# A change to a kernel

A Trainium2 kernel in raw Bass. Each change is traced through the code before it is run; then its result is given, and at the end why.

## The inputs

From the reference program:

~~~python
D_MODEL = 1024
BATCH = 1
SEQ = 512
DEPTH = 1
CHUNK = 64
CONV_WIDTH = D_MODEL // 2
CONV_GROUPS = 8
CONV_K = 3
ATTN_HEADS = 8
HEAD_DIM = 64
ATTN_WIDTH = ATTN_HEADS * HEAD_DIM
N_BRANCH = 2
Q_BLOCK = 128
FFN_HIDDEN = 2816
FFN_CONV_K = 3
EPS = 1e-6
IN_SPLITS = (CONV_WIDTH, CONV_WIDTH, CONV_WIDTH, ATTN_WIDTH, ATTN_WIDTH, ATTN_WIDTH, ATTN_HEADS, N_BRANCH * D_MODEL)
IN_WIDTH = sum(IN_SPLITS)
DEPTH_2 = 2
N_META = 16
N_MIXERS = 2
EXPAND = 2
D_INNER = EXPAND * D_MODEL
RMS_EPS = 1e-6
N_RWKV_LAYERS = (DEPTH_2 + 1) // 2
N_MLA_LAYERS = DEPTH_2 // 2
RWKV_HEAD = 64
RWKV_HEADS = D_INNER // RWKV_HEAD
DECAY_LORA = 64
AAA_LORA = 64
RWKV_WIDTHS = (D_INNER, D_INNER, D_INNER, D_INNER, DECAY_LORA, AAA_LORA)
N_LERP = len(RWKV_WIDTHS)
RWKV_IN = sum(RWKV_WIDTHS)
GN_EPS = 64e-5
MLA_HEADS = 16
QK_NOPE = 128
QK_ROPE = 64
V_HEAD = 128
Q_LORA = 512
KV_LORA = 256
MLA_IN = Q_LORA + KV_LORA + QK_ROPE + D_INNER
ROPE_THETA = 10000.0
_drawn_inputs = setup_inputs
def setup_inputs(seed=0):
    out = dict(first_inputs(seed))
    for name, value in second_inputs(seed + 1).items():
        if name != "x":
            out[name + "_2"] = value
    return out
def setup_inputs(seed=0):
    import zlib
    import numpy as np
    out = dict(_drawn_inputs(seed))
    spreads = {}
    factors = {'b_gate': 5.887,
     'rwkv_k_k_2': 3.159,
     'rwkv_ln_w_2': 3.003,
     'mla_q_norm_2': 5.014,
     'mla_kv_norm_2': 3.589,
     'rwkv_ln_b_2': 3.854}
    for name, (base, spread) in spreads.items():
        noise = np.random.default_rng([zlib.crc32(name.encode()), seed]).standard_normal(out[name].shape)
        drawn = base * np.exp(spread * noise) if base else spread * noise
        out[name] = __import__('jax').numpy.asarray(drawn.astype(out[name].dtype))
    for name, factor in factors.items():
        out[name] = (out[name] * factor).astype(out[name].dtype)
    return out
~~~

## The kernel

This version passes the check below. Parts that the changes do not touch are left out, as marked.

~~~python
import itertools
import math
from contextlib import ExitStack
import numpy as np
import concourse.bass as bass
from concourse import mybir
F32 = mybir.dt.float32
F32R = mybir.dt.float32r
BF16 = mybir.dt.bfloat16
ALU = mybir.AluOpType
ACT = mybir.ActivationFunctionType
AX_X = mybir.AxisListType.X
AX_XY = mybir.AxisListType.XY
P = 128
D = 1024
KD = D // P
# ... lines 17 to 19 left out
T2 = T1 + N_META
# ... lines 21 to 26 left out
HALVES2 = [(0, T2 // 2), (T2 // 2, T2 // 2)]
# ... lines 28 to 39 left out
ROWS = [
    [("cf0", 44), ("cf1", 44), ("w0", 16), ("a0", 16), ("qn", 4), ("kvn", 2)],
    [("cf2", 44), ("mu", 48), ("g_mix", 8), ("g_ffn", 8), ("g_f", 8), ("cm", 12)],
    [("k_k", 16), ("k_a", 16), ("r_k", 16), ("ln_w", 16), ("ln_b", 16), ("b_gate", 16), ("pre", 16), ("post", 16)],
# ... lines 44 to 50 left out
ROWS_USED = [sum(n for _, n in rows) for rows in ROWS]
UNITS = {}
# ... lines 53 to 57 left out
def program(nc, io, out):
    with ExitStack() as base:
        def sb(name, shape, dt=F32, stack=base):
            return stack.enter_context(nc.sbuf_tensor(name, shape, dt))
# ... lines 62 to 64 left out
        def region(kb):
            at = [int((kb + PARTS_KB) * 1024)]
            def put(name, shape, dt=F32):
                size = 4
                for n in shape[1:]:
                    size *= n
                with ExitStack() as room:
                    if at[0]:
                        room.enter_context(nc.sbuf_tensor(f"below_{name}", [P, at[0] // 4], F32))
                    buf = room.enter_context(nc.sbuf_tensor(name, shape, dt))
# ... lines 75 to 78 left out
        ps = base.enter_context(nc.psum_tensor("ps", [P, 8, 512], F32))
        ident = sb("ident", [P, P])
        ones = sb("ones", [P, P])
# ... lines 82 to 98 left out
        unit_done = sem("unit_done")
        def prm(name, j=0, n=1):
            return params[:, COL[name] + j:COL[name] + j + n]
        def prm_at(name, j):
            return params[:, bass.ds(j + COL[name], 1)]
        def load_unit(sp, u, s, src, first=False):
            if not first:
                sp.wait_ge(split_ready, u - 1)
            _, k, n = src.shape
# ... lines 108 to 110 left out
        def split_unit(pool, u, s, width=1024, first=False):
            pool.wait_ge(landed[s], landings(u, s))
            if not first:
                pool.wait_ge(unit_done, u - 1)
# ... lines 115 to 123 left out
        def product(dst, w, x, start, stop):
            nc.tensor.matmul(dst, w[0], x[0], start=start, stop=False)
            nc.tensor.matmul(dst, w[0], x[1], start=False, stop=False)
            return nc.tensor.matmul(dst, w[1], x[0], start=False, stop=stop)
        def wcols(w, c0, k=KD, n=P):
            return w.rearrange("(k p) n -> p k n", p=P)[:, 0:k, c0:c0 + n]
        def wcols_at(w, c, n=P):
            return w.rearrange("(k p) n -> p k n", p=P)[:, :, bass.ds(c, n)]
        sq_ready = sem("sq_ready")
        sq_summed = sem("sq_summed")
        ln_ready = sem("ln_ready")
        rs_ready = sem("rs_ready")
        y_ready = sem("y_ready")
        y_hi_ready = sem("y_hi_ready")
        y_lo_ready = sem("y_lo_ready")
        act_hi_ready = sem("act_hi_ready")
        even_lo_ready, odd_lo_ready = sem("even_lo_ready"), sem("odd_lo_ready")
        tiles_before = [0]
        norms_before = [0]
        class Norm:
            def __init__(self, x, tiles, halves, width, gain, bank, kb, slots=2, r=None):
                n = norms_before[0]
                put = region(kb)
                self.sq = put(f"norm{n}_sq", [P, 2, T2])
                self.r = r or put(f"norm{n}_r", [P, T2])
                self.ln = put(f"norm{n}_ln", [P, T2])
                self.y = put(f"norm{n}_y", [P, slots, T2]) if slots else None
                self.x, self.tiles, self.halves, self.gain, self.bank = x, tiles, halves, gain, bank
                self.cols = halves[-1][0] + halves[-1][1]
                self.width = width
                self.t0, self.n0 = tiles_before[0], norms_before[0]
                tiles_before[0] += tiles
                norms_before[0] += 1
            def act(self, act, wait_x):
                for j in range(self.tiles):
# ... lines 159 to 165 stand in the diff
                src = ps[:, self.bank, 0:self.cols] if len(self.halves) == 1 else \
                    ps[:, self.bank:self.bank + 2, 0:self.halves[0][1]]
                dst = self.ln[:, 0:self.cols] if len(self.halves) == 1 else \
                    self.ln[:, 0:self.cols].rearrange("p (a b) -> p a b", a=2)
                nc.scalar.activation(dst, src, ACT.Ln, scale=1.0 / self.width, bias=eps_col[:, 0:1]).then_inc(ln_ready, 1)
                act.wait_ge(ln_ready, self.n0 + 1)
                nc.scalar.activation(self.r[:, 0:self.cols], self.ln[:, 0:self.cols], ACT.Exp,
                                     scale=-0.5).then_inc(rs_ready, 1)
            def pe_tile(self, pe, j):
                pe.wait_ge(sq_ready, self.t0 + j + 1)
                for h, (at, n) in enumerate(self.halves):
                    mm = nc.tensor.matmul(ps[:, self.bank + h, 0:n], ones[:], self.sq[:, j % 2, at:at + n],
                                          start=(j == 0), stop=(j == self.tiles - 1))
                mm.then_inc(sq_summed, 1)
            def pe(self, pe):
                for j in range(self.tiles):
                    self.pe_tile(pe, j)
            def dve(self, dve, hi=None, lo=None, y=None):
                dve.wait_ge(rs_ready, self.n0 + 1)
                for j in range(self.tiles):
                    self.dve_tile(dve, j, hi, lo, y)
                if hi:
                    dve.wait_ge(y_lo_ready, hi_before[0])
            def dve_tile(self, dve, j, hi=None, lo=None, y=None):
                dst = y(j) if y else self.y[:, j % 2, 0:self.cols]
                nc.vector.scalar_tensor_tensor(out=dst, in0=self.x(j), scalar=self.gain(j),
                                               in1=self.r[:, 0:self.cols], op0=ALU.mult,
                                               op1=ALU.mult).then_inc(y_ready, 1)
                dve.wait_ge(y_ready, self.t0 + j + 1)
                if hi:
                    nc.vector.tensor_copy(hi(j), dst).then_inc(y_hi_ready, 1)
                    hi_before[0] += 1
                    dve.wait_ge(y_hi_ready, hi_before[0])
                    nc.vector.tensor_tensor(lo(j), dst, hi(j).bitcast(F32), ALU.subtract).then_inc(y_lo_ready, 1)
            def dve_parts(self, dve, hi, lo):
# ... lines 201 to 203 left out
                for j in range(self.tiles):
                    if j >= 4 and j % 2:
                        dve.wait_ge(odd_lo_ready, (self.p0 + j - 4) // 2 + 1)
                    nc.vector.scalar_tensor_tensor(out=self.y[:, j % 4, 0:self.cols], in0=self.x(j), scalar=self.gain(j),
                                                   in1=self.r[:, 0:self.cols], op0=ALU.mult, op1=ALU.mult).then_inc(y_ready, 1)
                    if j % 2:
                        dve.wait_ge(y_ready, self.t0 + j)
                        dve.wait_ge(act_hi_ready, self.p0 + j)
                        nc.vector.tensor_tensor(lo(j - 1), self.y[:, (j - 1) % 4, 0:self.cols], hi(j - 1).bitcast(F32),
                                                ALU.subtract).then_inc(even_lo_ready, 1)
                dve.wait_ge(even_lo_ready, (self.p0 + self.tiles) // 2)
            def act_parts(self, act, hi, p0):
                for j in range(self.tiles):
                    act.wait_ge(y_ready, self.t0 + j + 1)
                    nc.scalar.activation(hi(j), self.y[:, j % 4, 0:self.cols], ACT.Copy).then_inc(act_hi_ready, 1)
            def pool_parts(self, pool, hi, lo, p0):
                for j in range(1, self.tiles, 2):
                    pool.wait_ge(act_hi_ready, p0 + j + 1)
                    pool.wait_ge(y_ready, self.t0 + j + 1)
                    nc.gpsimd.tensor_tensor(lo(j), self.y[:, j % 4, 0:self.cols], hi(j).bitcast(F32),
# ... lines 224 to 255 left out
        x_rows = put("x_rows", [P, QB, D])
        x_sq = put("x_sq", [P, D])
        p_rows = put("p_rows", [P, 3, P])
        x_diag = put("x_diag", [P, QB + 1, P])
        meta_rows = put("meta_rows", [N_META, D])
# ... lines 261 to 276 left out
        norm_ffn = Norm(lambda j: xT[:, j, 0:T1], KD, HALVES1, D, lambda j: prm("g_ffn", j), 6, 8, slots=0)
        put = region(0)
        norm_ffn.sq = put("ffn_sq", [P, KD, T1])
# ... lines 280 to 318 left out
        CB, CC, CIN, QC, KC, VC, FC_, GC = 0, 512, 1024, 1536, 2048, 2560, 3072, 3080
        F_ROW = 64
        FROWS = slice(F_ROW, F_ROW + HEADS1)
        IN_UNITS = [("f", 0, 0), ("q", 0, 0), ("k", 0, 0), ("conv", 0, 0)] + [("v", j, 0) for j in range(4)] + [("conv", 0, 1)]
        FIRST_FILL = len(IN_UNITS)
        FILL_KINDS = [
            [[("conv", 0, 2)], [("conv", 1, 0), ("conv", 1, 1)], [("conv", 1, 2), ("conv", 2, 0)], [("q", 1, 0), ("k", 1, 0), ("conv", 2, 1)]],
            [[("conv", 2, 2)], [("conv", 3, 0), ("conv", 3, 1)], [("conv", 3, 2), ("gate", 0, 0)], [("q", 2, 0), ("k", 2, 0), ("gate", 1, 0)]],
            [[("gate", 2, 0)], [("gate", 3, 0), ("gate", 4, 0)], [("gate", 5, 0), ("gate", 6, 0)], [("q", 3, 0), ("k", 3, 0), ("gate", 7, 0)]],
            [[("gate", 8, 0)], [("gate", 9, 0), ("gate", 10, 0)], [("gate", 11, 0), ("gate", 12, 0)],
             [("gate", 13, 0), ("gate", 14, 0), ("gate", 15, 0)]],
        ]
        STEP_FILLS = {}
        for _i in range(4):
            for _b in range(QB):
                STEP_FILLS[_i, _b] = range(len(IN_UNITS), len(IN_UNITS) + len(FILL_KINDS[_i][_b]))
                IN_UNITS += FILL_KINDS[_i][_b]
        U_OUT, U_O, U_UP, U_DOWN = (UNITS[n][0] for n in ("out", "o", "up", "down"))
        assert len(IN_UNITS) == U_OUT
        USES = [sum(1 for n in range(u) if n % 2 == u % 2 and IN_UNITS[n][0] != "v") for u in range(U_OUT)]
        free = [sem(f"free{s}") for s in range(2)]
        x_step = sem("x_step")
        h_mm, h_hi_ev, h_lo_ev = sem("h_mm"), sem("h_hi_ev"), sem("h_lo_ev")
        f_step, v_out, c_step, cz_hi, qk_act = (sem(n) for n in ("f_step", "v_out", "c_step", "cz_hi", "qk_act"))
        a_scores, a_max, a_exp, a_norm = (sem(n) for n in ("a_scores", "a_max", "a_exp", "a_norm"))
        a_turned, a_pt, a_pv = sem("a_turned"), sem("a_pt"), sem("a_pv")
        at_h, at_l = sem("at_h"), sem("at_l")
        m_step = sem("m_step")
        x1_done = sem("x1_done")
        f_added, u_added, v_added = sem("f_added"), sem("u_added"), sem("v_added")
        up_w2, taps, up_gate, up_step, up_hi, up_lo = (sem(n) for n in ("up_w2", "taps", "up_gate", "up_step", "up_hi", "up_lo"))
        x2_mm, x2_done, e_sq, e_sum, e_r = (sem(n) for n in ("x2_mm", "x2_done", "e_sq", "e_sum", "e_r"))
        cst2, s_meta, meta_step = sem("cst2"), sem("s_meta"), sem("meta_step")
        s_h, lo_used, lora_ev = sem("s_h"), sem("lo_used"), sem("lora_ev")
        dx_ready, mx_done = sem("dx_ready"), sem("mx_done")
# ... lines 354 to 359 stand in the diff
        X_MEAN, X_ROOT, X_SCALE = QB + 2, QB + 3, QB + 3
        P_TURNED, P_COPIED, P_SCALED = 3, 6, 7
        ZEROED = 11
        IDENT, CAUSAL, HEADS, PADDED = (ZEROED + n for n in (1, 2, 6, 11))
        CONSTANTS = 3 + 6 + 4 + 1 + 24 + 2
        own1 = [slice(HD1 * e, HD1 * e + HD1) for e in range(2)]
        def in_src(u):
            kind, j, part = IN_UNITS[u]
            if kind == "v":
                return w_in.rearrange("(k p) n -> p k n", p=P)[:, 2 * j:2 * j + 2, VC:VC + 512]
            at = {"f": FC_ - F_ROW, "q": QC + P * j, "k": KC + P * j, "conv": [CC, CIN, CB][part] + P * j, "gate": GC + P * j}[kind]
            return wcols(w_in, at)
        def load_out(sp, m):
            u = U_OUT + m
            s = u % 2
            sp.wait_ge(split_ready, u - 1)
            dst = raw[s][:, 0:1024].rearrange("p (k n) -> p k n", k=KD)
            sp.dma_start(dst[:, 0:4, :], wcols(w_conv, P * m, 4)).then_inc(half_in[s], 16)
            sp.dma_start(dst[:, 4:8, :], wcols(w_attn, P * m, 4)).then_inc(landed[s], 16)
        def x_parts(hi, lo):
            return lambda k: (hi[:, k, 0:T1], lo[:, k, 0:T1])
        h_x, mix_x = x_parts(h_hi, h_lo), x_parts(mix_hi, mix_lo)
        def in_strip(pe, u):
            s = u % 2
            pe.wait_ge(split_ready, u + 1)
            if USES[u]:
                pe.wait_ge(free[s], USES[u])
            for k in range(KD):
                if u == 0:
                    pe.wait_ge(h_lo_ev, k + 1)
                mm = product(ps[:, s, :], block_of(s, k), h_x(k), k == 0, k == KD - 1)
            mm.then_inc(unit_done, 1)
        def v_unit(pe, u):
            j = IN_UNITS[u][1]
            pe.wait_ge(split_ready, u + 1)
# ... lines 395 to 401 left out
            mm.then_inc(unit_done, 1)
# ... lines 403 to 442 left out
        def ffn_sum(pe):
            pe.wait_ge(f_added, KD - 2)
            nc.tensor.matmul(ps[:, 6, :], ones[:], norm_ffn.sq[:, 0, :], start=True, stop=False)
            pe.wait_ge(sq_ready, KD)
            nc.tensor.matmul(ps[:, 6, :], ones[:], norm_ffn.sq[:, KD - 1, :], start=False, stop=True).then_inc(sq_summed, KD)
        def up_unit(pe, n):
# ... lines 449 to 461 left out
            mm.then_inc(unit_done, 1)
        def down_unit(pe, q):
# ... lines 464 to 472 left out
            if j < KF // 2 - 1:
# ... lines 474 to 476 left out
                mm.then_inc(unit_done, 1)
                return
            for m in range(4):
                for k in range(2):
                    mm = product(ps[:, 4 * e + m, :], block_of(s, 4 * k + m), x[k], False, k == 1)
                mm.then_inc(unit_done if m == 3 else x2_mm, 1)
        def norm_sums(pe):
            pe.wait_ge(x2_done, 2)
            pe.wait_ge(u_added, KD - 3)
            nc.tensor.matmul(ps[:, 4, :], ones[:], sq_v[:, X2_ORDER[0], :], start=True, stop=False)
            for p in (KD - 2, KD - 1):
                pe.wait_ge(e_sq, 2 * p + 1)
                mm = nc.tensor.matmul(ps[:, 4, :], ones[:], sq_v[:, X2_ORDER[p], :], start=False, stop=(p == KD - 1))
            mm.then_inc(e_sum, 1)
            pe.wait_ge(e_sq, 2 * KD)
            for p in range(V_ADDED + 1, KD):
                nc.tensor.matmul(ps[:, 5, :], ones[:], xT[:, X2_ORDER[p], 0:T1], start=(p == V_ADDED + 1), stop=False)
            pe.wait_ge(v_added, V_ADDED)
            nc.tensor.matmul(ps[:, 5, :], ones[:], xT[:, X2_ORDER[0], 0:T1], start=False, stop=True).then_inc(e_sum, 1)
        def lora_pe(pe):
# ... lines 497 to 499 left out
            for j in range(KD):
                pe.wait_ge(dx_ready, 2 * j + 1)
                for h, (at, n) in enumerate(HALVES2):
                    nc.tensor.matmul(ps[:, 2 + h, 0:n], lora_w[:, j, :], uT[:, j, 1 + at:1 + at + n], start=(j == 0), stop=False)
                pe.wait_ge(dx_ready, 2 * j + 2)
                for h, (at, n) in enumerate(HALVES2):
                    mm = nc.tensor.matmul(ps[:, 2 + h, 0:n], lora_mu[:, j, :], dx[:, j, at:at + n], start=False, stop=(j == KD - 1))
            mm.then_inc(lo_used, 1)
        def front_pe(pe):
# ... lines 509 to 564 left out
            for m in range(8):
# ... lines 566 to 585 left out
                mm.then_inc(unit_done, 1)
            for m in range(8):
# ... lines 588 to 597 left out
                mm.then_inc(unit_done, 1)
# ... lines 599 to 604 left out
        def unit_act(act, u):
# ... lines 606 to 613 left out
            act.wait_ge(unit_done, u + 1)
            if kind == "gate":
                nc.scalar.activation(gates[:, j, :], src, ACT.Tanh, scale=0.5, bias=prm("b_gate", j)).then_inc(free[u % 2], 1)
# ... lines 617 to 631 left out
        def front_act(act):
            for t in range(QB):
# ... lines 634 to 636 left out
                nc.scalar.activation(x_sq[:], x_rows[:, t, :], ACT.Square, accum_out=x_ss[:, 0, t:t + 1]).then_inc(x_step, 1)
# ... lines 638 to 640 left out
            nc.scalar.activation(x_sq[0:N_META, :], meta_rows[:], ACT.Square, accum_out=x_ss[0:N_META, 0, QB:QB + 1]).then_inc(x_step, 1)
# ... lines 642 to 645 left out
            for j in range(KD):
                act.wait_ge(h_mm, j + 1)
                nc.scalar.activation(h_hi[:, j, :], ps[:, 1 + j % 3, :], ACT.Copy, scale=prm("g_mix", j)).then_inc(h_hi_ev, 1)
            nc.scalar.preload_act_table_set(LOG_EXP)
            act.wait_ge(unit_done, 1)
# ... lines 651 to 668 left out
            act.wait_ge(unit_done, 8)
# ... lines 670 to 691 left out
            for j in range(KD):
                act.wait_ge(x1_done, j + 1)
                nc.scalar.activation(xg_hi[:, j, :], xT[:, j, 0:T1], ACT.Copy, scale=prm("g_ffn", j)).then_inc(h_hi_ev, 1)
                nc.scalar.activation(norm_ffn.sq[:, j, :], xT[:, j, 0:T1], ACT.Square).then_inc(sq_ready, 1)
# ... lines 696 to 709 left out
            for j in range(KD):
                for t in range(2):
                    nc.scalar.activation(lora_mu[:, j, 64 * t:64 * t + 64], lora_w[:, j, 64 * t:64 * t + 64], ACT.Copy,
                                         scale=prm("mu", 8 * (4 + t) + j)).then_inc(lora_ev, 1)
            nc.scalar.preload_act_table_set(LOG_EXP)
            for p, m in enumerate(X2_ORDER):
                act.wait_ge(x2_done, p + 1)
                nc.scalar.activation(sq_v[:, m, :], x2T[:, m, :], ACT.Square, scale=g_eps[:, m:m + 1]).then_inc(e_sq, 1)
                nc.scalar.activation(xT[:, m, 0:T1], x2T[:, m, :], ACT.Square).then_inc(e_sq, 1)
            for which, (ln, r) in enumerate(((ln_u[:], r_u[:]), (ln_f, r_f))):
                act.wait_ge(e_sum, which + 1)
                nc.scalar.activation(ln, ps[:, 4 + which, :], ACT.Ln, scale=1.0 / D,
# ... lines 722 to 729 left out
        def up_out(act, n):
            u = U_UP + n
            act.wait_ge(unit_done, u + 1)
            act.wait_ge(taps, 2 * (n - 4) + 2)
            nc.scalar.activation(up_raw[:, n % 4, 2:2 + T1], ps[:, u % 2, :], ACT.Copy).then_inc(free[u % 2], 1)
        def up_last_tap(act, n):
# ... lines 736 to 739 left out
            nc.scalar.activation(up_c[:, n % 2, 0, :], up_raw[:, n % 4, 2:2 + T1], ACT.Copy,
                                 scale=prm("cf2", n // 2 + KF * (n % 2))).then_inc(up_w2, 1)
# ... lines 742 to 751 left out
        def unit_dve(dve, u):
            kind, j, part = IN_UNITS[u]
            src, s = ps[:, u % 2, :], u % 2
            if kind == "conv" and part:
                dve.wait_ge(unit_done, u + 1)
# ... lines 757 to 771 left out
            elif kind == "k":
                dve.wait_ge(unit_done, u + 1)
# ... lines 774 to 781 left out
        def conv_taps(dve, u):
            j, s = IN_UNITS[u][1], u % 2
            dve.wait_ge(free[s], USES[u] + 1)
            nc.vector.tensor_scalar(cu[:, 0, :], cprod[:, 2:2 + T1], prm("cm", 8 + j), None, ALU.mult).then_inc(c_step, 1)
            for k in range(2):
                dve.wait_ge(c_step, 4 * j + 1 + k)
                nc.vector.scalar_tensor_tensor(out=cu[:, 1 - k, :], in0=cprod[:, k:k + T1], scalar=prm("cm", 4 * k + j),
# ... lines 789 to 792 left out
        def front_dve(dve):
            dve.wait_ge(x_step, QB + 1)
            nc.vector.tensor_scalar(x_ss[:, 1, :], x_ss[:, 0, :], 1.0 / D, EPS, ALU.mult, ALU.add).then_inc(x_step, 1)
# ... lines 796 to 803 left out
            nc.vector.tensor_scalar(prm("b_gate", 0, 16), prm("b_gate", 0, 16), 0.5, None, ALU.mult).then_inc(p_turned, 1)
            for j in range(KD):
                dve.wait_ge(h_hi_ev, j + 1)
                nc.vector.scalar_tensor_tensor(out=h_lo[:, j, :], in0=ps[:, 1 + j % 3, :], scalar=prm("g_mix", j),
# ... lines 808 to 828 left out
            nc.vector.tensor_tensor(g_both[:], prm("g_f", 0, KD), prm("pre", 0, KD), ALU.mult)
            dve.wait_ge(meta_step, 2)
            nc.vector.tensor_tensor(u_meta[:], ps[:, 6, 0:KD * N_META].rearrange("p (k n) -> p k n", k=KD),
                                    prm("pre", 0, KD).unsqueeze(2).to_broadcast([P, KD, N_META]), ALU.mult).then_inc(meta_step, 1)
# ... lines 833 to 858 left out
            for m in range(8):
                dve.wait_ge(unit_done, U_OUT + m + 1)
# ... lines 861 to 870 left out
            for m in range(8):
                dve.wait_ge(unit_done, U_O + m + 1)
# ... lines 873 to 880 left out
            for j in range(KD):
                nc.vector.scalar_tensor_tensor(out=norm_ffn.y[:, j % 4, 0:T1], in0=xT[:, j, 0:T1], scalar=prm("g_ffn", j),
# ... lines 883 to 898 left out
            dve.wait_ge(unit_done, U_DOWN)
# ... lines 900 to 902 left out
            for p, m in enumerate(X2_ORDER):
                if m % 4 == 3:
                    dve.wait_ge(unit_done, U_DOWN + KF - 1 + p // 4)
# ... lines 906 to 925 left out
            for t in range(4):
# ... lines 927 to 929 left out
                for j in range(KD):
                    nc.vector.scalar_tensor_tensor(out=mixed[t][:, j, :], in0=dx[:, j, :], scalar=prm("mu", 8 * t + j),
                                                   in1=uT[:, j, 1:1 + T2], op0=ALU.mult, op1=ALU.add).then_inc(mx_done, 1)
            dve.wait_ge(e_r, 4)
            for j in range(KD):
                nc.vector.scalar_tensor_tensor(out=x2T[:, j, :], in0=x2T[:, j, :], scalar=prm("g_f", j), in1=r_f,
# ... lines 936 to 943 left out
        def ffn_add(dve, j):
            dve.wait_ge(sq_ready, j + 1)
            if j >= 2:
                dve.wait_ge(f_added, j - 1)
            nc.vector.tensor_tensor(norm_ffn.sq[:, 0, :], norm_ffn.sq[:, 0, :], norm_ffn.sq[:, j, :], ALU.add).then_inc(f_added, 1)
        def xg_low(dve, m):
            dve.wait_ge(h_hi_ev, KD + m + 1)
            nc.vector.scalar_tensor_tensor(out=xg_lo[:, m, :], in0=xT[:, m, 0:T1], scalar=prm("g_ffn", m),
# ... lines 952 to 956 left out
        def late_out(dve, n):
            u = U_UP + n
            dve.wait_ge(unit_done, u + 1)
            nc.vector.tensor_tensor(up_raw[:, n % 4, 2:2 + T1], ps[:, u % 2, :], norm_ffn.r[:, 0:T1], ALU.mult).then_inc(free[u % 2], 1)
        def up_taps(dve, n):
            ab = n % 2
            dve.wait_ge(up_w2, n + 1)
            for k in range(2):
                if k:
                    dve.wait_ge(taps, 2 * n + 1)
                nc.vector.scalar_tensor_tensor(out=up_c[:, ab, 1 + k, :], in0=up_raw[:, n % 4, 1 - k:1 - k + T1],
                                               scalar=prm(("cf1", "cf0")[k], n // 2 + KF * ab), in1=up_c[:, ab, k, :],
# ... lines 969 to 972 left out
        def front_pool(pool):
# ... lines 974 to 978 left out
            nc.gpsimd.memset(ones[:], 1.0).then_inc(cst, 1)
# ... lines 980 to 1011 left out
            nc.gpsimd.tensor_tensor(g_eps[:], prm("g_f", 0, KD), prm("g_f", 0, KD), ALU.mult).then_inc(cst2, 1)
# ... lines 1013 to 1022 left out
            for _ in constants:
# ... lines 1024 to 1061 left out
        PARAM_ROWS = {
# ... lines 1063 to 1068 left out
            "post": io["norm_post_2"].rearrange("k (r c) -> (k r) c", c=P),
# ... lines 1070 to 1077 left out
        def front_sp(sp):
# ... lines 1079 to 1097 left out
            for q in range(KF):
                j, e = q // 2, 1 - q % 2
                load_unit(sp, U_DOWN + q, (U_DOWN + q) % 2, w_down[:, 2 * j:2 * j + 2, 512 * e:512 * e + 512])
                if q == 2:
                    sp.wait_ge(unit_done, U_DOWN)
# ... lines 1103 to 1154 left out
        FA = {"kp0": 2, "rr0": 3, "kk0": 4, "sq": 5, "e_in": 6, "e_neg": 7, "e_ex": 8, "ln": 9, "rn": 10, "bon": 11, "v": 13, "ec": 14}
# ... lines 1156 to 1184 left out
        def a_products(pe, i, n):
            kind, h = ITEMS[n]
            bank = ITEM_BANK[n]
            cols = slice(h * (T2 // 2), (h + 1) * (T2 // 2))
# ... lines 1189 to 1196 left out
            if kind in "rkvg":
# ... lines 1198 to 1200 left out
                for k in range(KD):
                    if i == 0 and h == 0:
                        pe.wait_ge(mx_done, KD * t + k + 1)
                    for m in own:
                        mm = nc.tensor.matmul(dst[m, :], raw_k[t % 2][:, k, m], mixed[t][:, k, cols], start=(k == 0), stop=(k == KD - 1))
# ... lines 1206 to 1208 left out
            else:
# ... lines 1210 to 1215 left out
                for m in own:
                    mm = nc.tensor.matmul(dst[m, :], wz[:, "wa".index(kind), m], wa_in[:, cols], start=True, stop=True)
                mm.then_inc(a_mm, 1)
                yield
        U_WO, U_IN, U_M, U_MO = (UNITS[n][0] for n in ("wkv_out", "mla_in", "mla", "mla_out"))
# ... lines 1221 to 1224 left out
        WO_BANKS = [(0, 1), (0, 1), (4, 7), (2, 3), (0, 1), (2, 3), (0, 1), (4, 5)]
        LEFT_BANKS = [(4, 5), (2, 3), (0, 1)]
        WO_ORDER = [3, 4, 5, 6, 0, 1, 2, 7]
        wo_ev, m_out = sem("wo_ev"), sem("m_out")
        def wo_unit(pe, n):
            u = U_WO + n
            pe.wait_ge(split_ready, u + 1)
            if n < 14 or n > 15:
                m, half = WO_TILES[n]
                pairs = range(KD * half, (KD if half == 0 else PAIRS - 2 if m < EARLY else PAIRS))
                todo = [(k - KD * half, k, WO_BANKS[m], k == 0, k == (PAIRS - 3 if m < EARLY else PAIRS - 1)) for k in pairs]
                if half == 0:
# ... lines 1237 to 1246 left out
                    elif m > 4:
                        pe.wait_ge(m_out, {5: 1, 6: 2, 7: 5}[m])
            else:
                tiles = (0, 1) if n == 14 else (2,)
                pe.wait_ge(wo_ev, 6)
                pe.wait_ge(m_out, 3 if n == 14 else 4)
                todo = [(len(tiles) * j + q, PAIRS - 2 + j, LEFT_BANKS[m], j == 0, j == 1) for q, m in enumerate(tiles) for j in range(2)]
            for q, (b, k, banks, start, stop) in enumerate(todo):
                if k >= READY:
                    pe.wait_ge(z_pool, 4 * (k + 1))
                for h in range(2):
# ... lines 1258 to 1260 left out
                    if h == 1 and q == len(todo) - 1:
                        mm.then_inc(unit_done, 1)
                    yield
        def pass_pe(pe, i, A, B, Cs):
# ... lines 1265 to 1268 left out
            def fill(k):
                for _ in range(k):
# ... lines 1271 to 1397 left out
        def ssk(pe, i):
            pe.wait_ge(fa, 14 * i + FA["sq"])
# ... lines 1400 to 1412 left out
        def pass_act(act, i, A, B, Cs):
# ... lines 1414 to 1481 left out
            def factors_k():
# ... lines 1483 to 1486 left out
                nc.scalar.activation(sq_b[:, t], k_b[:, t], ACT.Square, scale=prm_at("k_k", i)).then_inc(fa, 1)
# ... lines 1488 to 1499 left out
            def gn_square():
                act.wait_ge(yy_ev, 3 * c + 3)
                ge(act, yn_ev, c)
                nc.scalar.activation(ysq_b, y_c[:, t], ACT.Square).then_inc(ysq_ev, 1)
            def partial_out(m):
                act.wait_ge(unit_done, U_WO + 2 * m + 2)
                for h, bank in enumerate(WO_BANKS[m]):
                    nc.scalar.activation(mT[:, m, h * (T2 // 2):(h + 1) * (T2 // 2)], ps[:, bank, 0:T2 // 2], ACT.Copy).then_inc(wo_ev, 1)
# ... lines 1508 to 1591 left out
        def early_pads(dve):
# ... lines 1593 to 1598 left out
            nc.vector.tensor_scalar(omka[:], prm("k_a", 0, 16), -1.0, 1.0, ALU.mult, ALU.add).then_inc(pads, 2)
# ... lines 1600 to 1701 left out
        def pass_pool(pool, i, A, B, Cs):
# ... lines 1703 to 1745 left out
            for n in {PAIRS: (0, 1, 2), PAIRS + 1: (3, 4, 5, 6, 7, 8)}.get(i, ()):
                split_unit(pool, U_WO + n, (U_WO + n) % 2)
# ... lines 1748 to 1763 left out
        def out_src(w, c, half):
            cols = slice(c, c + P) if isinstance(c, int) else bass.ds(c, P)
            return w.rearrange("(k p) n -> p k n", p=P)[:, KD * half:KD * half + KD, cols]
        def wo_load(sp, n):
            u = U_WO + n
# ... lines 1769 to 1827 left out
            for s, w in enumerate((io["rwkv_w2_2"][0], io["rwkv_a2_2"][0])):
                src = w[:, P * i:P * i + P] if isinstance(i, int) else w[:, bass.ds(P * i, P)]
                sp.dma_start(wz[C * s:C * s + C, s, :], src).then_inc(s_wa, 16)
        def all_passes(eng, body):
            for i in range(PAIRS + 2):
                if i == 1:
                    eng.wait_ge(pads, PADS)
                    eng.wait_ge(zeroed, 3)
                    eng.wait_ge(s_h, 16)
                body(eng, i, i < PAIRS, 1 <= i <= PAIRS, i >= 2)
        put = region(67)
        mT = put("mT", [P, KD, T2])
        put = region(0)
        gate = put("gate", [P, MH, T1])
        z2_hi = put("z2_hi", [P, MH, T1], F32R)
        z2_lo = region(0)("z2_lo", [P, MH, T1], F32R)
        cq_hi, cq_lo = (put(n, [P, 4, T1], F32R) for n in ("cq_hi", "cq_lo"))
        ckv_hi, ckv_lo = (put(n, [P, 2, T2], F32R) for n in ("ckv_hi", "ckv_lo"))
        kr_hi, kr_lo = (put(n, [P, T2], F32R) for n in ("kr_hi", "kr_lo"))
        cos_t, sin_t = put("cos_t", [P, T2]), put("sin_t", [P, T2])
        r_pre1 = put("r_pre1", [P, T2])
        v_tok = put("v_tok", [P, QB + 1, 2, P])
        kn_hi, kn_lo = (put(n, [P, T2], F32R) for n in ("kn_hi", "kn_lo"))
        qn_hi, qn_lo = (put(n, [P, T1], F32R) for n in ("qn_hi", "qn_lo"))
        qr = put("qr", [P, 2, T1], F32R)
        q_rot = put("q_rot", [P, T1])
        q_sw = put("q_sw", [P, T1])
        nmax, psum_r, prec = put("nmax", [P, 2]), put("psum_r", [P, 2]), put("prec", [P, 2])
        ssq, fin_r = put("ssq", [P, 2 * QB]), put("fin_r", [P, 2 * QB])
        assert put.end <= 121, put.end
        put = region(121)
        u2_hi = put("u2_hi", [P, KD, T2], F32R)
        u2_lo = put("u2_lo", [P, KD, T2], F32R)
        assert put.end <= 155
        put = region(4)
# ... lines 1863 to 1869 stand in the diff
        norm_kv = Norm(lambda j: ckv[:, j, :], 2, HALVES2, 256, lambda j: prm("kvn", j), 4, put.end + 13)
        h_rows = region(46)("h_rows", [P, QB, D])
        probT, prob, z_t = xT[:, 0:5, 0:T1], xT[:, 5:7, :], xT[:, 7, 0:T1]
        put = region(64)
        o_tok = put("o_tok", [P, QB, D])
        squares = put("squares", [P, QB, D])
        put = region(121)
        h_fin = put("h_fin", [P, QB, D])
        post_row = put("post_row", [P, D])
        h_rows_kept = nc.dram_tensor("h_rows_kept", [P, QB, D], F32, kind="Internal").ap()
        h_added = sem("h_added")
        s_tab, in_ev, k_step = sem("s_tab"), sem("in_ev"), sem("k_step")
        up_mm, fill_act, fill_dve = sem("up_mm"), sem("fill_act"), sem("fill_dve")
        gate_raw, gate_ev = sem("gate_raw"), sem("gate_ev")
        q_step = sem("q_step")
        sc_mm, sc_max, sc_exp, sc_rec, sc_norm = (sem(n) for n in ("sc_mm", "sc_max", "sc_exp", "sc_rec", "sc_norm"))
        pt_mm, pt_ev, oo_mm, zt_ev = (sem(n) for n in ("pt_mm", "pt_ev", "oo_mm", "zt_ev"))
        zh_ev, zl_ev = sem("zh_ev"), sem("zl_ev")
        o_mm, o_sq, o_eps, o_r, o_step, o_ev, s_out = (sem(n) for n in ("o_mm", "o_sq", "o_eps", "o_r", "o_step", "o_ev", "s_out"))
        mla_in = io["mla_w_in_2"][0]
        IN_KV, IN_ROPE, IN_G = 512, 768, 832
        q_up = io["mla_w_q_up_2"][0].rearrange("(k p) n -> p k n", p=P)
        kv_up = io["mla_w_kv_up_2"][0].rearrange("(k p) n -> p k n", p=P)
        QW = 128 + ROPE
        TAIL = [(N_META, T1)]
        LO0 = KD
        CQ_READY, CKV_READY = hi_before[0] + 4, hi_before[0] + 6
        MLA_UNITS = [("gate", 0), ("gate", 1), ("A", 0), ("gate", 2)]
        for _h in range(MH):
            if _h % 2 == 0:
                MLA_UNITS.append(("B", _h // 2))
            elif _h < MH - 1:
                MLA_UNITS.append(("A", _h // 2 + 1))
            if _h + 3 < MH:
                MLA_UNITS.append(("gate", _h + 3))
# ... lines 1905 to 1914 left out
        FILLS = [("gate", 0), ("gate", 1), ("rope", 0), ("ka", 0), ("qn", 0), ("kb", 0), ("gate", 2)]
# ... lines 1916 to 1920 left out
        FILL_BANK = [6, 4, 5, 6, 4, 5, 6] + [BANK_OF[kind] for kind, _ in FILLS[7:]]
        BANK_BEFORE = [max((m for m in range(n) if FILL_BANK[m] == FILL_BANK[n]), default=None) for n in range(len(FILLS))]
        BY_ACT = [kind != "gate" for kind, _ in FILLS]
        BY_DVE = [kind in ("rope", "ka", "qn", "kb") for kind, _ in FILLS]
        ACT_AFTER = list(itertools.accumulate(int(b) for b in BY_ACT))
        DVE_AFTER = list(itertools.accumulate(int(b) for b in BY_DVE))
        MM_AFTER = list(itertools.accumulate(int(kind not in ("gate", "kb")) for kind, _ in FILLS))
# ... lines 1928 to 1986 left out
        def fill(pe, n, part=None):
# ... lines 1988 to 2002 left out
            if kind == "gate":
                for k in (range(KD) if part is None else range(4 * part, 4 * part + 4)):
                    mm = product(ps[:, bank, :], block_of(s, k), (u2_hi[:, k, N_META:T2], u2_lo[:, k, N_META:T2]), k == 0, k == KD - 1)
                if part != 0:
                    mm.then_inc(unit_done, 1)
# ... lines 2008 to 2014 left out
            elif kind in ("ka", "kb"):
                pe.wait_ge(y_lo_ready, CKV_READY)
                at, cols = HALVES2[kind == "kb"]
                for k in range(2):
                    mm = product(ps[:, bank, 0:cols], w_cols(s, 1024 + P * k), (ckv_hi[:, k, at:at + cols], ckv_lo[:, k, at:at + cols]),
                                 k == 0, k == 1)
                mm.then_inc(unit_done if kind == "kb" else up_mm, 1)
# ... lines 2022 to 2029 left out
        def filled(eng, n):
            kind, _ = FILLS[n]
            if kind in ("gate", "kb"):
                eng.wait_ge(unit_done, unit_of(FILLS[n]) + 1)
            else:
                eng.wait_ge(up_mm, MM_AFTER[n])
        def fill_out(act, item):
# ... lines 2037 to 2050 left out
            elif kind in ("ka", "kb"):
                at, cols = HALVES2[kind == "kb"]
                nc.scalar.activation(kn_hi[:, at:at + cols], ps[:, bank, 0:cols], ACT.Copy).then_inc(fill_act, 1)
# ... lines 2054 to 2069 left out
        def low_out(dve, item):
            kind, _ = item
# ... lines 2072 to 2077 left out
            else:
                at, cols = HALVES2[kind == "kb"]
                nc.vector.tensor_tensor(kn_lo[:, at:at + cols], ps[:, bank, 0:cols], kn_hi[:, at:at + cols].bitcast(F32),
# ... lines 2081 to 2170 left out
        def head_pe(pe, h):
            slots = items_of(h)
            def between(slot):
                for item in slots[slot]:
# ... lines 2175 to 2197 left out
        def out_pe(pe):
# ... lines 2199 to 2203 left out
            out_cells(pe, 0, [(1, 1)]).then_inc(unit_done, 1)
            out_cells(pe, 1, [(2, 0), (2, 1), (3, 0), (3, 1), (1, 1)]).then_inc(unit_done, 1)
            for k in range(2, MH - 2):
                pe.wait_ge(split_ready, U_MO + k + 1)
                pe.wait_ge(zl_ev, k + 1)
                out_cells(pe, k, ALL_CELLS).then_inc(unit_done, 1)
# ... lines 2210 to 2218 left out
        def head_act(act, h):
            slots = items_of(h)
            for t in range(QB):
# ... lines 2222 to 2231 left out
                if t:
                    for item in slots[t - 1]:
# ... lines 2234 to 2297 left out
        with nc.Block() as block:
            @block.sync
            def _(sp):
# ... lines 2301 to 2325 left out
                sp.wait_ge(unit_done, UNIT_AT["gate", MH - 1] + 1)
# ... lines 2327 to 2339 left out
            def _(pool):
                front_pool(pool)
                pool.wait_ge(pads, MIDDLE_PADS)
                all_passes(pool, pass_pool)
                for n in range(9, 18):
                    split_unit(pool, U_WO + n, (U_WO + n) % 2)
                for u in range(U_IN, UNIT_AT["B", 0] + 1):
                    split_mla(pool, u)
                for h in range(MH - 1):
                    if h + 3 < MH:
                        split_mla(pool, UNIT_AT["gate", h + 3])
                    if h:
                        z_low(pool, h - 1)
                    if h < MH - 2:
                        split_mla(pool, UNIT_AT["BA"[(h + 1) % 2], (h + 2) // 2])
                for k in range(2):
                    split_mla(pool, U_MO + k)
                z_low(pool, MH - 2)
                split_mla(pool, U_MO + 2)
                z_low(pool, MH - 1)
                for k in range(3, MH):
                    split_mla(pool, U_MO + k)
                for t in range(QB):
                    pool.wait_ge(o_sq, t + 1)
                    nc.gpsimd.tensor_scalar(ssq[:, QB + t:QB + t + 1], ssq[:, t:t + 1], EPS, None, ALU.add).then_inc(o_eps, 1)
                    pool.wait_ge(o_eps, t + 1)
                    nc.gpsimd.tensor_tensor(fin_r[:, t:t + 1], ssq[:, QB + t:QB + t + 1], eps_col[:, 3:4], ALU.pow).then_inc(o_r, 1)
            @block.tensor
            def _(pe):
                front_pe(pe)
                all_passes(pe, pass_pe)
                sums_after = {10: (0,), 11: (1,), 13: (2,), 14: (3,), 15: (4, 5), 16: (6,), 17: (7,)}
                for n in range(7, 18):
                    for _ in wo_unit(pe, n):
                        pass
                    if n == 10:
# ... lines 2376 to 2381 stand in the diff
                    for k in range(KD):
                        for b, (at, cols) in zip(banks, parts):
                            mm = product(ps[:, b, 0:cols], block_of(u % 2, k), (u2_hi[:, k, at:at + cols], u2_lo[:, k, at:at + cols]),
                                         k == 0, k == KD - 1)
                    mm.then_inc(unit_done, 1)
                pe.wait_ge(split_ready, U_IN + 2)
                def by_tiles(n, i):
                    j = WO_ORDER[i]
                    mm = product(ps[:, n, :], block_of((U_IN + n) % 2, j), (u2_hi[:, j, N_META:T2], u2_lo[:, j, N_META:T2]),
                                 i == 0, i == KD - 1)
                    if i == KD - 1:
                        mm.then_inc(unit_done, 1)
                BEHIND = 5
                for i, j in enumerate(WO_ORDER):
                    pe.wait_ge(h_added, i + 1)
                    if i >= 2:
                        pe.wait_ge(x_copied, KD + i - 1)
                    for t in range(QB):
                        mm = nc.tensor.transpose(ps[:, 2 + i % 2, P * t:P * t + P], xT[:, j, N_META + P * t:N_META + P * t + P], ident[:])
                    mm.then_inc(x_turned, 1)
                    norm_pre1.pe_tile(pe, i)
                    pe.wait_ge(even_lo_ready, LO0 + i + 1)
                    by_tiles(0, i)
                    if i >= BEHIND:
                        by_tiles(1, i - BEHIND)
                for i in range(KD - BEHIND, KD):
                    by_tiles(1, i)
                pe.wait_ge(x_copied, 2 * KD)
                in_unit(2, (2,), TAIL)
                in_unit(3, (3,), TAIL)
                in_unit(4, (4, 5), HALVES2)
                norm_q.pe(pe)
                pe.wait_ge(in_ev, 2)
                in_unit(5, (0, 1), HALVES2)
                pe.wait_ge(in_ev, 4)
                in_unit(6, (2, 3), HALVES2)
                norm_kv.pe(pe)
                for n in range(7):
                    fill(pe, n)
                for h in range(MH):
                    head_pe(pe, h)
                out_pe(pe)
            @block.scalar
            def _(act):
                front_act(act)
# ... lines 2427 to 2433 stand in the diff
                    nc.scalar.activation(h_rows[:, :, P * j:P * j + P], ps[:, 2 + i % 2, :].rearrange("p (a b) -> p a b", b=P),
                                         ACT.Copy).then_inc(x_copied, 1)
                for i, j in enumerate(WO_ORDER):
                    act.wait_ge(h_added, i + 1)
                    nc.scalar.activation(u2_hi[:, j, :], xT[:, j, :], ACT.Copy, scale=prm("pre", 8 + j)).then_inc(act_hi_ready, 1)
                    act.wait_ge(sq_summed, norm_pre1.t0 + i - 1)
                    nc.scalar.activation(norm_pre1.sq[:, i % 2, :], xT[:, j, :], ACT.Square).then_inc(sq_ready, 1)
                    if i:
                        rows_out(i - 1)
                norm_pre1.act_r(act)
                rows_out(KD - 1)
                norm_q.act(act, lambda e, j: e.wait_ge(in_ev, j + 1))
                norm_kv.act(act, lambda e, j: e.wait_ge(in_ev, j + 5))
                act.wait_ge(unit_done, U_IN + 7)
                for q in range(4):
                    mv = nc.scalar.activation(k_sw[32 * q:32 * q + 32, :].rearrange("p (a b) -> p a b", a=2),
                                              ps[32 * (q ^ 1):32 * (q ^ 1) + 32, 2:4, 0:T2 // 2], ACT.Copy)
                mv.then_inc(in_ev, 1)
                for g in range(2):
                    gate_silu(act, g)
                for n in range(2, 6):
                    fill_out(act, FILLS[n])
                for h in range(MH):
                    head_act(act, h)
                for t in range(QB):
                    act.wait_ge(o_mm, t + 1)
                    nc.scalar.activation(squares[:, t, :].rearrange("p (a b) -> p a b", a=2), ps[:, OUT_BANK[t]:OUT_BANK[t] + 2, :],
                                         ACT.Square, scale=D ** -0.5, accum_out=ssq[:, t:t + 1]).then_inc(o_sq, 1)
            @block.vector
            def _(dve):
                front_dve(dve)
                all_passes(dve, pass_dve)
                for j, m in enumerate(WO_ORDER):
                    dst = mT[:, m, :].rearrange("p (a b) -> p a b", a=2)
                    if m < EARLY:
                        b0 = LEFT_BANKS[m][0]
                        dve.wait_ge(wo_ev, 6)
                        dve.wait_ge(unit_done, U_WO + (15, 15, 16)[m])
                        nc.vector.tensor_tensor(dst, ps[:, b0:b0 + 2, 0:T2 // 2], dst, ALU.add).then_inc(m_out, 1)
                    else:
                        b0 = WO_BANKS[m][0]
                        dve.wait_ge(unit_done, U_WO + WO_TILES.index((m, 1)) + 1)
                        nc.vector.tensor_copy(dst, ps[:, b0:b0 + 2, 0:T2 // 2]).then_inc(m_out, 1)
                dve.wait_ge(m_out, KD)
                def low_part(i):
                    j = WO_ORDER[i]
                    dve.wait_ge(act_hi_ready, KD + i + 1)
                    nc.vector.scalar_tensor_tensor(out=u2_lo[:, j, :], in0=xT[:, j, :], scalar=prm("pre", 8 + j),
                                                   in1=u2_hi[:, j, :].bitcast(F32), op0=ALU.mult,
                                                   op1=ALU.subtract).then_inc(even_lo_ready, 1)
                dve.wait_ge(rs_ready, norm_post0.n0 + 1)
                dve.wait_ge(s_h, 32)
                for i, j in enumerate(WO_ORDER):
                    nc.vector.scalar_tensor_tensor(out=mT[:, j, :], in0=mT[:, j, :], scalar=prm("post", j), in1=norm_post0.r[:],
                                                   op0=ALU.mult, op1=ALU.mult).then_inc(y_ready, 1)
                    dve.wait_ge(y_ready, norm_post0.t0 + i + 1)
                    nc.vector.tensor_tensor(xT[:, j, :], xT[:, j, :], mT[:, j, :], ALU.add).then_inc(h_added, 1)
# ... lines 2491 to 2495 left out
                for m in range(4):
                    dve.wait_ge(unit_done, U_IN + m + 1)
                    nc.vector.tensor_tensor(cq[:, m, :], ps[:, m, :], r_pre1[:, N_META:T2], ALU.mult).then_inc(in_ev, 1)
                two = lambda ap: ap.rearrange("p (a b) -> p a b", a=2)
                def ckv_out(m):
                    b = (4, 0)[m]
                    dve.wait_ge(unit_done, U_IN + m + 5)
# ... lines 2503 to 2546 left out
                for t in range(QB):
                    dve.wait_ge(o_r, t + 1)
                    for half in range(2):
                        cols = slice(512 * half, 512 * half + 512)
                        nc.vector.scalar_tensor_tensor(out=o_tok[:, t, cols], in0=ps[:, OUT_BANK[t] + half, :], scalar=fin_r[:, t:t + 1],
                                                       in1=post_row[:, cols], op0=ALU.mult, op1=ALU.mult).then_inc(o_step, 1)
                        dve.wait_ge(o_step, 2 * t + half + 1)
                        nc.vector.tensor_tensor(o_tok[:, t, cols], o_tok[:, t, cols], h_fin[:, t, cols], ALU.add).then_inc(o_ev, 1)
# ... lines 2555 to 2565 left out
def kernel(**inputs):
# ... lines 2567 to 2572 left out
    for name, a in given.items():
        arrays[f"in_{name}_dram"] = a
        io[name] = nc.dram_tensor(f"in_{name}_dram", a.shape, mybir.dt.from_np(a.dtype), kind="ExternalInput").ap()
    out = nc.dram_tensor("out_0_dram", (1, T1, D), F32, kind="ExternalOutput").ap()
# ... lines 2577 to 2579 left out
~~~

## The check

Each version is built for the chip and then run in the instruction-level simulator with its race detector on. The run must end, and the outputs must be finite and agree with the reference within bounds. A version can fail by a data race, a semaphore race, a deadlock, NaN or inf, wrong values, a read of memory that it has not written, or a refusal by the build. The simulator fills memory that was never written with NaN and refuses most reads of bytes that still belong to an earlier tile.

## Change 1, to the kernel above

~~~diff
--- before.py
+++ after.py
@@ -159,7 +159,10 @@
                     wait_x(act, j)
                     if self.t0 + j >= 2:
                         act.wait_ge(sq_summed, self.t0 + j - 1)
-                    nc.scalar.activation(self.sq[:, j % 2, 0:self.cols], self.x(j), ACT.Square).then_inc(sq_ready, 1)
+                    x, sq = self.x(j), self.sq[:, j % 2, 0:self.cols]
+                    if len(x.shape) == 3:
+                        sq = sq.rearrange("p (a b) -> p a b", a=2)
+                    nc.scalar.activation(sq, x, ACT.Square).then_inc(sq_ready, 1)
                 self.act_r(act)
             def act_r(self, act):
                 act.wait_ge(sq_summed, self.t0 + self.tiles)
@@ -354,6 +357,7 @@
         rw_landed = [sem(f"rw_landed{s}") for s in range(2)]
         FREE_IN = [sum(1 for n in range(U_OUT) if n % 2 == s and IN_UNITS[n][0] != "v") for s in range(2)]
         LATE = 4
+        WARM = 7
         X2_ORDER = (4, 5, 6, 7, 0, 1, 2, 3)
         V_ADDED = 3
         K_UNIT = [IN_UNITS.index(("k", i, 0)) for i in range(4)]
@@ -1863,7 +1867,8 @@
         cq, ckv = put("cq", [P, 4, T1]), put("ckv", [P, 2, T2])
         k_sw, cos_r, sin_r = (put(n, [P, T2]) for n in ("k_sw", "cos_r", "sin_r"))
         k_rot = cos_r
-        norm_post0 = Norm(lambda j: mT[:, WO_ORDER[j], :], KD, HALVES2, D, lambda j: prm("post", WO_ORDER[j]), 6, 86, slots=0)
+        last_banks = ps[:, WO_BANKS[WO_ORDER[-1]][0]:WO_BANKS[WO_ORDER[-1]][1] + 1, 0:T2 // 2]
+        norm_post0 = Norm(lambda j: mT[:, WO_ORDER[j], :] if j < KD - 1 else last_banks, KD, HALVES2, D, lambda j: prm("post", WO_ORDER[j]), 6, 86, slots=0)
         norm_pre1 = Norm(lambda j: xT[:, WO_ORDER[j], :], KD, HALVES2, D, lambda j: prm("pre", 8 + WO_ORDER[j]), 6, 99, slots=0,
                          r=r_pre1)
         norm_q = Norm(lambda j: cq[:, j, :], 4, HALVES1, 512, lambda j: prm("qn", j), 6, put.end)
@@ -2376,6 +2381,9 @@
                         pe.wait_ge(gn_ln, PAIRS)
                     for j in sums_after.get(n, ()):
                         norm_post0.pe_tile(pe, j)
+                pe.wait_ge(m_out, KD)
+                for _ in range(WARM):
+                    nc.tensor.matmul(ps[:, 1, 0:T2 // 2], ones[:], norm_post0.sq[:, 1, 0:T2 // 2], start=True, stop=True)
                 def in_unit(n, banks, parts):
                     u = U_IN + n
                     pe.wait_ge(split_ready, u + 1)
@@ -2427,7 +2435,12 @@
                 act.wait_ge(pads, EARLY_PADS)
                 all_passes(act, pass_act)
                 nc.scalar.preload_act_table_set(LOG_EXP)
-                norm_post0.act(act, lambda e, j: e.wait_ge(m_out, j + 1))
+                def last_tile(e, j):
+                    if j < KD - 1:
+                        e.wait_ge(m_out, j + 1)
+                    else:
+                        e.wait_ge(unit_done, U_WO + 18)
+                norm_post0.act(act, last_tile)
                 def rows_out(i):
                     j = WO_ORDER[i]
                     act.wait_ge(x_turned, KD + i + 1)
~~~

### Trace

1. The diff, in order.
   - `Norm.act`: binds `x` and `sq`. If `x` has three dims, `sq` is viewed as `p (a b) -> p a b`. `sq_ready` is still incremented once per tile.
   - New constant `WARM = 7`.
   - `last_banks`: a PSUM view of the last tile's banks. `norm_post0.x(7)` now returns it in place of `mT[:, 7, :]`.
   - PE, after the output units: waits `m_out >= KD`, then issues seven matmuls into `ps[:, 1, 0:264]` from `norm_post0.sq[:, 1, 0:264]`.
   - ACT: `last_tile` waits `m_out` for j < 7 and `unit_done >= U_WO + 18` for j = 7.

2. Shapes. T1 is 512, so T2 is 528 and T2 // 2 is 264. `WO_ORDER[-1]` is 7 and `WO_BANKS[7]` is (4, 5), so the slice is `ps[:, 4:6, 0:264]`, [128, 2, 264]. `sq` is [128, 528] and its view is [128, 2, 264], so they match. Tile 0 gives `mT[:, 3, :]`, two dims, and keeps the old form. `norm_pre1`, `norm_q` and `norm_kv` pass two-dim operands and are unchanged. ScalarE may read fp32 from PSUM, and `act_r` already reads two adjacent banks this way. `.shape` is already used on such operands in `load_unit`. Legal.

3. Does the PSUM view hold the same numbers as `mT[:, 7, :]`? The DVE line for m = 7 (not below EARLY, since `unit_done` for early tiles is indexed by three values) is `tensor_copy(dst, ps[:, b0:b0 + 2, 0:T2 // 2])` with b0 = 4, split a = 2. That is a plain fp32 copy, so the squares are identical in the same column order. The multiply by `prm("post", j)` on DVE still takes `mT`. Same values.

4. Is tile 7 complete at `U_WO + 18`? Units n = 0..17 each increment `unit_done` once, on the last h = 1 matmul, so `U_WO + 18` means unit 17 has finished. Units 14 and 15 are the leftovers, for tiles (0, 1) and (2,). Whatever index the unprinted `WO_TILES` gives (7, 1), it is at most 17. Matmuls complete in program order by the Trainium skill's TensorE page, so the earlier half is covered too. PE alone increments `unit_done` in the printed lines, so no other increment can meet this wait early.

5. Deadlock among the new waits? For tile 0, ACT waits `m_out` 1. For tile 4 (m = 0) it waits `m_out` 5 and `sq_summed` t0 + 3, supplied by tile 2 after n = 13. For tile 7 it waits `unit_done` U_WO + 18 and `sq_summed` t0 + 6, supplied by tile 5 after n = 15. PE reaches `pe_tile(7)` after unit 17, and its `sq_ready` t0 + 8 comes from that ACT instruction. The new `m_out >= 8` comes from DVE, whose last copy needs at most U_WO + 18, already signalled. DVE waits there on no later PE instruction. The chain ends.

6. Does dropping `m_out` 8 on ACT uncover a later write? ACT's next writes are `ln` and `r`, at about 90.1 to 94.3 KiB in that region's coordinates. `mT` starts at 67 and takes 16.5, ending at 83.5. The unfinished DVE copy writes only `mT[:, 7]`. ACT has already waited for `m_out` 7. Later ACT reads of `xT` wait on `h_added`, which DVE raises after `m_out` 8. Nothing relied on the dropped count.

7. Are banks 4 and 5 rewritten under ACT's read? `pe_tile(7)` waits `sq_ready` t0 + 8, the completion of that read. The next printed writer is `in_unit(4, (4, 5), HALVES2)`, much later on PE. DVE's read of the same banks is covered by `m_out` 8, which PE now waits for. Ordered on both sides.

8. Warm matmuls, destination. Bank 1 was used by m = 0, 1, 4, 6 and by leftover m = 2 through `LEFT_BANKS[2]` = (0, 1). The `partial_out` reads of early tiles precede `wo_ev` 6. DVE's reads of m = 4, 6 and 2 are m_out numbers 2, 4 and 7. The wait for 8 closes them all. The next writer is `by_tiles(1, 0)` at i = 5, whose first product has start = True on the same engine; it clears the bank's bits and overwrites, so the seven sums leave no trace. ACT meanwhile reads banks 6 and 7 in `act_r`, a different pair.

9. Warm matmuls, source. Slot 1 holds tile 7's squares, as 7 % 2 = 1, written before `sq_ready` t0 + 8, which PE has passed. All are finite fp32 with `ones`, as in `pe_tile`. `norm_pre1.sq` starts at 99 KiB, clear of 86 to 90.1. The slot overlaps `ckv_lo` and `kr_hi` by address, but their contents depend on in-units issued later on PE, and matmuls complete in order. Trip 1 and trip 7 read the same bytes and write the same columns.

10. ACT and DVE on banks 4 and 5 at once? ACT's Square waits U_WO + 18, and DVE's copy waits on the same stage's end. No semaphore separates the two reads, so they may overlap in every quadrant. The Trainium skill's PSUM page says two engines on one bank and quadrant collide on silicon even when both read, and that such reads can return wrong data. This is a real chip hazard. For the check, both are reads of settled bytes: either order gives the same value, and no write meets them. Whether the simulator's bank rule counts a pair of reads is not shown by the printed lines. This item stays open.

11. Weighing. Shapes, values, counts and bank reuse all close. The riskiest new access is ACT's read of `last_banks` beside DVE's `tensor_copy`. Its data is closed by `e.wait_ge(unit_done, U_WO + 18)` and its reuse by the `sq_ready` and `m_out` waits on PE. Only a detector that treats read against read on one bank as a conflict would refuse it, and then as B. With no write involved, a pass is somewhat the likelier forecast.

Verdict before the run: it passes the check (chance of passing: 60 in 100).

### Result

The version failed with a data race.

~~~text
PsumBankConflict: PSUM bank conflict (core 0): Activation READ(ps) and the earlier DVE READ(ps) both use PSUM bank 4, partitions 0-31, and nothing orders them: the earlier instruction is DVE instruction #1764 and engine Activation is only synchronized with DVE instructions through #1763.
Prior Instruction I-27159 : DVE TensorCopy wait:S[unit_done]>=141 out=[dt.float32@mT_set+3696:[[4224, 128], [1, 528]]] in=[dt.float32@ps_set+2048:[[4096, 128], [512, 2], [1, 264]]]  update:S[m_out]++1
Current Instruction I-23289 : ACT Activation wait:S[sq_summed]>=14 out=[dt.float32@norm1_sq_set+528:[[1056, 128], [1, 528]]] in=[dt.float32@ps_set+2048:[[4096, 128], [512, 2], [1, 264]], 0, 1, 0] func=ActivationFunctionType.Square  update:S[sq_ready]++1
~~~

## Trying a fix

Step 10 found it: Activation's Square of `last_banks` and DVE #1764, the `tensor_copy` for m = 7, both read bank 4. Activation is synchronized only through #1763. Waiting for `sq_ready` before the copy orders them and keeps Square independent of `m_out` 8.

~~~diff
--- before.py
+++ after.py
@@ -2487,4 +2487,6 @@
                         b0 = WO_BANKS[m][0]
                         dve.wait_ge(unit_done, U_WO + WO_TILES.index((m, 1)) + 1)
+                        if m == WO_ORDER[-1]:
+                            dve.wait_ge(sq_ready, norm_post0.t0 + KD)
                         nc.vector.tensor_copy(dst, ps[:, b0:b0 + 2, 0:T2 // 2]).then_inc(m_out, 1)
                 dve.wait_ge(m_out, KD)
~~~

The copy now follows the completed Square, at `sq_ready` 8 + 8 = 16, so banks 4 and 5 have one reader at a time. Square needs only `m_out` 7, unit 17 and `sq_summed` 14, none dependent on the last copy, so no cycle forms. Later `sq_ready` increments follow `h_added`, after this wait. The remaining risk is a second fault in the newly reached warm matmuls or reused space. Chance of passing: 88 in 100.

The patched version passed the check.

The pass confirms that one wait on DVE closes the reported conflict, and it showed no second fault; the patched version was not run on a chip. The patch cures the fault and keeps the Square on `last_banks`, the warm matmuls and `last_tile`. It gives up the overlap of the two reads: DVE's last copy now follows the Square. The opposite order, ACT waiting for `m_out` 8, would give up the Square's independence of that copy.

## Why change 1 failed

The rule that decides the case is bank ownership, not data flow: two engines that use one PSUM bank in the same 32-partition quadrant need an order between them, even when both only read. The message applies it, and the Trainium skill's PSUM page states it. Before the change, ACT squared `mT[:, 7, :]` in SBUF after `m_out` 8, so it neither touched these banks there nor ran ahead of the copy.

A chip would be harmed if the reads overlap: that page measures a ScalarE read with a VectorE read raising `PSUM_COLLISION`, mostly with wrong data. This kernel's overlap on a chip was not run.

The trace in hindsight. Step 10 found the exact pair and the chip hazard, and left open whether the check counts two reads. Its sentence "For the check, both are reads of settled bytes: either order gives the same value, and no write meets them" holds for the order of the reads, but it is no ground for a pass. The PSUM page it cited counts two reads, so the missing order was ground to forecast a failure. Step 11 went wrong in its weighing, with "With no write involved, a pass is somewhat the likelier forecast".

Step 6 says "Nothing relied on the dropped count". That holds for the SBUF buffers it listed, but `m_out` 8 would also have placed the DVE copy before ACT's new read of the banks. Step 7's "Ordered on both sides" covers ACT's read and DVE's read against later PE writes, not against each other.

Step 5's figures `sq_summed` t0 + 3 for tile 4 and t0 + 6 for tile 7 agree with the code.

To carry over. When an engine's PSUM read is moved off a copied tile onto the bank itself, look for a wait that orders it against the other engine's copy out of that bank; shared readiness from PE orders neither reader against the other, and accesses by two engines to one bank and quadrant, two reads included, collide when they overlap.
